# Per-layer embedding projection moved from split float32r products to direct fp32 matmuls on the raw weight slot

A Trainium2 kernel in raw Bass, reviewed for correctness before it was run.

## The reference

~~~python
import math
import jax, jax.numpy as jnp
from jax import lax
import numpy as np
D_MODEL = 1024
BATCH = 1
SEQ = 256
DEPTH = 4
N_MIXERS = 3
N_A = (DEPTH + 2) // 3
N_B = (DEPTH + 1) // 3
N_C = DEPTH // 3
CONV_WIDTH = 3
RET_HEADS = 4
RET_DK = D_MODEL // RET_HEADS
RET_DV = 2 * RET_DK
RET_VDIM = RET_HEADS * RET_DV
RET_CHUNK = 128
ROPE_BASE = 10000.0
SGU_HALF = 3 * D_MODEL
SGU_GROUPS = 4
SGU_GD = SGU_HALF // SGU_GROUPS
SGU_CHUNK = 128
N_EXPERTS = 16
N_GROUPS = 4
EXPERTS_PER_GROUP = N_EXPERTS // N_GROUPS
TOP_K = 2
D_EXPERT = D_MODEL // 2
PLE_DIM = 256
ALPHA = (2 * DEPTH) ** 0.25
BETA = (8 * DEPTH) ** -0.25
LN_EPS = 1e-5
kernel_name = "hybrid_conv_retention_sgu_moe_deepnorm"
def _layer_norm(x, g, b):
    xf = x.astype(jnp.float32)
    mu = jnp.mean(xf, axis=-1, keepdims=True)
    xc = xf - mu
    var = jnp.mean(xc * xc, axis=-1, keepdims=True)
    return (xc * lax.rsqrt(var + LN_EPS) * g + b).astype(x.dtype)
def _short_conv_mixer(x, w_in, conv_w, w_out):
    bch = x @ w_in
    b_gate, c_gate, h = jnp.split(bch, 3, axis=-1)
    z = c_gate * h
    zc = lax.conv_general_dilated(
        z, conv_w[:, None, :].astype(z.dtype),
        window_strides=(1,), padding=[(CONV_WIDTH - 1, 0)],
        dimension_numbers=("NWC", "WIO", "NWC"),
        feature_group_count=D_MODEL)
    return (b_gate * zc) @ w_out
def _rotary(t, cos, sin):
    t1, t2 = jnp.split(t, 2, axis=-1)
    return jnp.concatenate([t1 * cos - t2 * sin, t2 * cos + t1 * sin], axis=-1)
def _retention_mixer(x, w_in, w_out):
    bsz, seq, _ = x.shape
    n_chunks = seq // RET_CHUNK
    proj = x @ w_in
    q, k, v, g = jnp.split(proj, [D_MODEL, 2 * D_MODEL, 2 * D_MODEL + RET_VDIM], axis=-1)
    q = q.astype(jnp.float32).reshape(bsz, seq, RET_HEADS, RET_DK)
    k = k.astype(jnp.float32).reshape(bsz, seq, RET_HEADS, RET_DK) * (RET_DK ** -0.5)
    v = v.astype(jnp.float32).reshape(bsz, seq, RET_HEADS, RET_DV)
    pos = jnp.arange(seq, dtype=jnp.float32)
    inv_freq = 1.0 / (ROPE_BASE ** jnp.linspace(0.0, 1.0, RET_DK // 2, dtype=jnp.float32))
    ang = pos[:, None] * inv_freq[None, :]
    cos = jnp.cos(ang)[:, None, :]
    sin = jnp.sin(ang)[:, None, :]
    q = _rotary(q, cos, sin)
    k = _rotary(k, cos, sin)
    def to_chunks(t):
        return t.reshape(bsz, n_chunks, RET_CHUNK, RET_HEADS, -1).transpose(1, 0, 3, 2, 4)
    qc, kc, vc = to_chunks(q), to_chunks(k), to_chunks(v)
    log_gamma = jnp.log(1.0 - 2.0 ** (-5.0 - jnp.arange(RET_HEADS, dtype=jnp.float32)))
    idx = jnp.arange(RET_CHUNK, dtype=jnp.float32)
    diff = idx[:, None] - idx[None, :]
    decay_mask = jnp.where(diff >= 0,
                           jnp.exp(log_gamma[:, None, None] * jnp.maximum(diff, 0.0)), 0.0)
    q_decay = jnp.exp(log_gamma[:, None] * (idx[None, :] + 1.0))
    k_decay = jnp.exp(log_gamma[:, None] * (RET_CHUNK - 1.0 - idx[None, :]))
    chunk_decay = jnp.exp(log_gamma * RET_CHUNK)
    scores = jnp.einsum("nbhcd,nbhsd->nbhcs", qc, kc) * decay_mask[None, None]
    inner = jnp.einsum("nbhcs,nbhse->nbhce", scores, vc)
    def step(state, inp):
        q_i, k_i, v_i = inp
        cross = jnp.einsum("bhcd,bhde->bhce", q_i, state) * q_decay[None, :, :, None]
        state = state * chunk_decay[None, :, None, None] + jnp.einsum(
            "bhcd,bhce->bhde", k_i * k_decay[None, :, :, None], v_i)
        return state, cross
    state0 = jnp.zeros((bsz, RET_HEADS, RET_DK, RET_DV), jnp.float32)
    _, cross = lax.scan(step, state0, (qc, kc, vc))
    o = (inner + cross).transpose(1, 0, 3, 2, 4).reshape(bsz, seq, RET_HEADS, RET_DV)
    mu = jnp.mean(o, axis=-1, keepdims=True)
    oc = o - mu
    o = oc * lax.rsqrt(jnp.mean(oc * oc, axis=-1, keepdims=True) + LN_EPS)
    o = o.reshape(bsz, seq, RET_VDIM).astype(x.dtype)
    return (jax.nn.silu(g) * o) @ w_out
def _sgu_mixer(x, w_in, ln_g, ln_b, w_s, b_s, w_out):
    bsz, seq, _ = x.shape
    n_chunks = seq // SGU_CHUNK
    z = jax.nn.gelu(x @ w_in, approximate=False)
    u, v = jnp.split(z, 2, axis=-1)
    v = _layer_norm(v, ln_g, ln_b).reshape(bsz, n_chunks, SGU_CHUNK, SGU_GROUPS, SGU_GD)
    causal = jnp.tril(jnp.ones((SGU_CHUNK, SGU_CHUNK), w_s.dtype))
    ws = w_s * causal[None]
    vs = jnp.einsum("gts,bnsgd->bntgd", ws, v) + b_s.T[None, None, :, :, None]
    return (u * vs.reshape(bsz, seq, SGU_HALF)) @ w_out
def _moe(h, router_w, router_b, w_gate, w_up, w_down):
    bsz, seq, d = h.shape
    hf = h.reshape(bsz * seq, d)
    scores = jax.nn.sigmoid((hf @ router_w).astype(jnp.float32))
    sel = scores + router_b.astype(jnp.float32)
    grp = lax.top_k(sel.reshape(-1, N_GROUPS, EXPERTS_PER_GROUP), 2)[0].sum(-1)
    g_idx = jnp.argmax(grp, axis=-1)
    in_group = (jnp.arange(N_EXPERTS) // EXPERTS_PER_GROUP)[None, :] == g_idx[:, None]
    _, e_idx = lax.top_k(jnp.where(in_group, sel, -jnp.inf), TOP_K)
    w = jnp.take_along_axis(scores, e_idx, axis=-1)
    w = w / jnp.sum(w, axis=-1, keepdims=True)
    combine = jnp.sum(jax.nn.one_hot(e_idx, N_EXPERTS, dtype=jnp.float32) * w[..., None],
                      axis=1).astype(h.dtype)
    y = jnp.zeros_like(hf)
    for e in range(N_EXPERTS):
        he = jax.nn.silu(hf @ w_gate[e]) * (hf @ w_up[e])
        y = y + combine[:, e:e + 1] * (he @ w_down[e])
    return y.reshape(bsz, seq, d)
def setup_inputs(seed: int = 0) -> dict:
    key = jax.random.key(seed)
    ks = jax.random.split(key, 24)
    def nrm(k, shape, scale):
        return jax.random.normal(k, shape, jnp.float32) * scale
    return {
        "x": nrm(ks[0], (BATCH, SEQ, D_MODEL), 1.0),
        "p": nrm(ks[1], (DEPTH, BATCH, SEQ, PLE_DIM), 1.0),
        "a_w_in": nrm(ks[2], (N_A, D_MODEL, 3 * D_MODEL), D_MODEL ** -0.5),
        "a_conv_w": nrm(ks[3], (N_A, CONV_WIDTH, D_MODEL), CONV_WIDTH ** -0.5),
        "a_w_out": nrm(ks[4], (N_A, D_MODEL, D_MODEL), D_MODEL ** -0.5 * BETA),
        "b_w_in": nrm(ks[5], (N_B, D_MODEL, 2 * D_MODEL + 2 * RET_VDIM), D_MODEL ** -0.5),
        "b_w_out": nrm(ks[6], (N_B, RET_VDIM, D_MODEL), RET_VDIM ** -0.5 * BETA),
        "c_w_in": nrm(ks[7], (N_C, D_MODEL, 2 * SGU_HALF), D_MODEL ** -0.5),
        "c_ln_g": 1.0 + nrm(ks[8], (N_C, SGU_HALF), 0.02),
        "c_ln_b": nrm(ks[9], (N_C, SGU_HALF), 0.02),
        "c_w_s": nrm(ks[10], (N_C, SGU_GROUPS, SGU_CHUNK, SGU_CHUNK), 0.5 * SGU_CHUNK ** -0.5),
        "c_b_s": 1.0 + nrm(ks[11], (N_C, SGU_GROUPS, SGU_CHUNK), 0.1),
        "c_w_out": nrm(ks[12], (N_C, SGU_HALF, D_MODEL), SGU_HALF ** -0.5 * BETA),
        "router_w": nrm(ks[13], (D_MODEL, N_EXPERTS), D_MODEL ** -0.5),
        "router_b": nrm(ks[14], (N_EXPERTS,), 0.01),
        "moe_w_gate": nrm(ks[15], (DEPTH, N_EXPERTS, D_MODEL, D_EXPERT), D_MODEL ** -0.5),
        "moe_w_up": nrm(ks[16], (DEPTH, N_EXPERTS, D_MODEL, D_EXPERT), D_MODEL ** -0.5),
        "moe_w_down": nrm(ks[17], (DEPTH, N_EXPERTS, D_EXPERT, D_MODEL), D_EXPERT ** -0.5 * BETA),
        "ln_g": 1.0 + nrm(ks[18], (DEPTH, 2, D_MODEL), 0.02),
        "ln_b": nrm(ks[19], (DEPTH, 2, D_MODEL), 0.02),
        "ple_w_proj": nrm(ks[20], (DEPTH, PLE_DIM, D_MODEL), PLE_DIM ** -0.5),
        "ple_w_gate": nrm(ks[21], (DEPTH, D_MODEL, D_MODEL), D_MODEL ** -0.5),
        "ple_b_gate": nrm(ks[22], (DEPTH, D_MODEL), 0.02),
    }
def reference(x, p, a_w_in, a_conv_w, a_w_out, b_w_in, b_w_out, c_w_in, c_ln_g, c_ln_b,
              c_w_s, c_b_s, c_w_out, router_w, router_b, moe_w_gate, moe_w_up, moe_w_down,
              ln_g, ln_b, ple_w_proj, ple_w_gate, ple_b_gate):
    for i in range(DEPTH):
        mixer, slot = i % N_MIXERS, i // N_MIXERS
        if mixer == 0:
            mix = _short_conv_mixer(x, a_w_in[slot], a_conv_w[slot], a_w_out[slot])
        elif mixer == 1:
            mix = _retention_mixer(x, b_w_in[slot], b_w_out[slot])
        else:
            mix = _sgu_mixer(x, c_w_in[slot], c_ln_g[slot], c_ln_b[slot],
                             c_w_s[slot], c_b_s[slot], c_w_out[slot])
        x = _layer_norm(ALPHA * x + mix, ln_g[i, 0], ln_b[i, 0])
        ffn = _moe(x, router_w, router_b, moe_w_gate[i], moe_w_up[i], moe_w_down[i])
        x = _layer_norm(ALPHA * x + ffn, ln_g[i, 1], ln_b[i, 1])
        emb = p[i] @ ple_w_proj[i]
        gate = jax.nn.sigmoid(x @ ple_w_gate[i] + ple_b_gate[i])
        x = x + gate * emb
    return x
_drawn_inputs = setup_inputs
def setup_inputs(seed=0):
    import zlib
    import numpy as np
    out = dict(_drawn_inputs(seed))
    spreads = {}
    factors = {'c_ln_g': 26.394, 'c_ln_b': 22.346, 'ple_b_gate': 3.499}
    for name, (base, spread) in spreads.items():
        noise = np.random.default_rng([zlib.crc32(name.encode()), seed]).standard_normal(out[name].shape)
        drawn = base * np.exp(spread * noise) if base else spread * noise
        out[name] = __import__('jax').numpy.asarray(drawn.astype(out[name].dtype))
    for name, factor in factors.items():
        out[name] = (out[name] * factor).astype(out[name].dtype)
    return out
~~~

## The kernel before

This version passed the check below.

Parts that the change does not touch are left out, as marked.

~~~python
import numpy as np
import concourse.bass as bass
from concourse import mybir
from contextlib import ExitStack
P = 128
D = 1024
SEQ = 256
T = SEQ // P
DEPTH = 4
KD = D // P
NB = 512
HEADS, DK, DV = 4, 256, 512
VD = HEADS * DV
SGU, SGROUPS = 3 * D, 4
SGD = SGU // SGROUPS
SVB = SGD // 2
NE, NG, EPG = 16, 4, 4
FE = D // 2
PLE = 256
NBLK = NG + 1
ALPHA = float((2 * DEPTH) ** 0.25)
LN_EPS = 1e-5
RING = 6
HIGH = 4
SLOT = 4 * NB
W_SLOTS_EXPERT = 6
W_SLOTS_GROUP = EPG * W_SLOTS_EXPERT
MIXER_SLOTS = {0: (2 * 3 * D // NB, 4), 1: (2 * (2 * D + 2 * VD) // NB, 2 * VD // NB),
# ... lines 29 to 63 left out
def build(nc, A, out):
    F = mybir.dt.float32
    FR = mybir.dt.float32r
    I32 = mybir.dt.int32
    ALU = mybir.AluOpType
    ACT = mybir.ActivationFunctionType
    X = mybir.AxisListType.X
    starts = slot_starts()
    ctx = ExitStack()
    with ctx:
        def sb(name, *shape, dt=F):
            return ctx.enter_context(nc.sbuf_tensor(name, [P, *shape], dt))
        def sem(name):
            return ctx.enter_context(nc.semaphore(name))
        WORK = 18432
# ... lines 79 to 126 left out
        psum = ctx.enter_context(nc.psum_tensor("psum", [P, 8, NB], F))
# ... lines 128 to 138 left out
        rg = view(8192, T * VD, "p (t n) -> p t n", t=T)
        turned = [view(12288 + D * i, D, "p (h n) -> p h n", h=2 * HEADS) for i in range(3)]
        qkT = view(12288, 2 * KD * SEQ, "p (a j n) -> p a j n", a=2, j=KD)
        sT = view(16384, HEADS * 3 * P, "p (h n) -> p h n", h=HEADS)
        rot = view(17920, T * DK, "p (t a n) -> p t a n", t=T, a=2)
        oT = pair(0, 12288, VD // P * SEQ, "p (j n) -> p j n", j=VD // P)
        su = view(0, T * SGU, "p (t n) -> p t n", t=T)
        sv = view(6144, T * SGU, "p (t n) -> p t n", t=T)
        c_ln = view(12288, 2 * SGU, "p (a n) -> p a n", a=2)
        uvT = [view(12288, T * SGU, "p (j t n) -> p j t n", of=work_r, t=T, n=P),
               view(6144, T * SGU, "p (t j n) -> p j t n", of=work_r, t=T, n=P)]
        pick = view(0, T * NBLK * P, "p (t n) -> p t n", t=T)
        place = view(1280, NBLK * SEQ, "p (b n) -> p b n", of=work_r, b=NBLK)
        xg = pair(2560, 3584, KD * P, "p (j n) -> p j n", j=KD)
        y = pair(4608, 9728, NBLK * D, "p (b n) -> p b n", b=NBLK)
        hid = view(14848, 2 * FE, "p (a n) -> p a n", a=2)
        hT = pair(15872, 16896, 2 * FE, "p (a j n) -> p a j n", a=2, j=4)
        logitsT = view(2560, SEQ, "p n -> p n")
        cmp1, cmp2 = [view(a, T * NG * 16, "p (r i j) -> p r i j", i=4, j=4) for a in (2816, 2944)]
        ple = view(0, T * D, "p (t n) -> p t n", t=T)
        sgu_w = emb[:, 0, 0:512].rearrange("p (g s) -> p g s", g=SGROUPS)
        sgu_wT = emb[:, 0, 512:1024].rearrange("p (g s) -> p g s", g=SGROUPS)
        decay = emb[:, 0, :].rearrange("p (h n) -> p h n", h=HEADS)
        p_in = emb[:, 1, 0:T * PLE].rearrange("p (t n) -> p t n", t=T)
        pT = [emb_r[:, D + 512 * i:D + 512 * (i + 1)].rearrange("p (j n) -> p j n", j=2) for i in (1, 0)]
        s_const = sem("constants_loaded")
        s_x = [sem(f"x_loaded{t}") for t in range(T)]
        s_ident = sem("identity_loaded")
        hi_ready, lo_ready = sem("hi_ready"), sem("lo_ready")
        rw_zeroed, logitsT_in_psum, logitsT_ready = (sem("rw_zeroed"), sem("logitsT_in_psum"),
                                                     sem("logitsT_ready"))
        rw_hi_ready, rw_ready = sem("rw_hi_ready"), sem("rw_ready")
        xt_hi = sem("xt_hi")
        pt_hi, xg_hi, ht_hi, y_hi = sem("pt_hi"), sem("xg_hi"), sem("ht_hi"), sem("y_hi")
        oT_hi = sem("oT_hi")
        s_ones, comb_ready = sem("ones_set"), sem("comb_ready")
        slot_full = [sem(f"slot_full{i}") for i in range(RING)]
        weights_used = sem("weights_used")
        xt_in_psum, xt_ready = sem("xt_in_psum"), sem("xt_ready")
        x_tile_ready = sem("x_tile_ready")
        mix_done, mix_read = sem("mix_done"), sem("mix_read")
        dve_step = sem("dve_step")
        p_loaded, lnp_loaded, bg_loaded = sem("p_loaded"), sem("lnp_loaded"), sem("bg_loaded")
        pt_in_psum, pt_ready = sem("pt_in_psum"), sem("pt_ready")
        logits_done, score_ready = sem("logits_done"), sem("score_ready")
        emb_in_psum, emb_ready = sem("emb_in_psum"), sem("emb_ready")
        ghot_ready, rank_in_psum = sem("ghot_ready"), sem("rank_in_psum")
        flag_ready, pick_ready = sem("flag_ready"), sem("pick_ready")
        xg_in_psum, xg_ready = sem("xg_in_psum"), sem("xg_ready")
        cg_in_psum, cg_ready = sem("cg_in_psum"), sem("cg_ready")
        place_in_psum, y_banks_free = sem("place_in_psum"), sem("y_banks_free")
        sig_ready, silu_ready, h_ready = sem("sig_ready"), sem("silu_ready"), sem("h_ready")
        ht_in_psum, ht_ready = sem("ht_in_psum"), sem("ht_ready")
        ffn_done = sem("ffn_done")
        ple_done, ple_arg, ple_sig = sem("ple_done"), sem("ple_arg"), sem("ple_sig")
        proj_in_psum = [sem(f"proj_in_psum{i}") for i in range(DEPTH)]
        proj_ready = [sem(f"proj_ready{i}") for i in range(DEPTH)]
        z_ready = {i: sem(f"z_ready{i}") for i in range(0, DEPTH, 3)}
# ... lines 197 to 212 left out
        OV = ["full", "split_hi", "split_lo", "ht_hi", "y_hi", "used", "sig", "silu", "h", "ht_in_psum", "ht", "y_saved"]
        ov = [{n: sem(f"over_{n}{i}") for n in OV} for i in range(DEPTH)]
        N_CONST = 9
        block = ctx.enter_context(nc.Block())
        def wait_block(eng, L, b, t, tile0):
            if t == 0:
                eng.wait_ge(tile0, b + 1)
            else:
                eng.wait_ge(weights_used, starts[L][0] + 2 * (b + 1))
        def wait_rows(eng, L, t, tile0, count, end):
            if t == 0:
                eng.wait_ge(tile0, count)
            else:
                eng.wait_ge(weights_used, end)
        def group_jobs(q):
            return [(2 * q + i, t) for t in range(T) for i in range(2)]
        def expert_slots(L, i):
            return starts[L][2] + 2 * (i + 1)
        GATE_AT, UP_AT, LAST_AT = (0, 2, 5, 8), (1, 3, 6, 9), 11
        @block.sync
        def _(sp):
            def load(n, src):
                if n >= RING:
                    sp.wait_ge(weights_used, n - RING + 1)
                sp.dma_start(raw[:, n % RING, :], src).then_inc(slot_full[n % RING], 16)
            def load_columns(n, w, order):
                v = w.rearrange("(p j) n -> p j n", j=KD)
                for b in order:
                    for half in range(2):
                        if n >= RING:
                            sp.wait_ge(weights_used, n - RING + 1)
                        sp.dma_start(raw[:, n % RING, :].rearrange("p (j n) -> p j n", j=4),
                                     v[:, 4 * half:4 * half + 4, b * NB:(b + 1) * NB]
                                     ).then_inc(slot_full[n % RING], 16)
                        n += 1
                        if n == 2:
# ... lines 249 to 254 left out
            for L in range(DEPTH):
# ... lines 256 to 277 left out
                with sp.Fori(0, NG) as g:
                    for i, (w, e) in enumerate(order):
                        for half in range(2):
                            k = n_exp + 2 * i + half
                            sp.wait_ge(weights_used, k - RING + 1 + W_SLOTS_GROUP * g)
                            sp.dma_start(raw[:, k % RING, :], w[g, e, :, half * SLOT:(half + 1) * SLOT]
                                         ).then_inc(slot_full[k % RING], 16)
                v = A["ple_w_gate"][L].rearrange("(p j) n -> p (j n)", j=KD)
                for i in range(4):
# ... lines 287 to 289 left out
                with sp.If(crowded > 0):
                    group = sp.value_load(flag[0:1, 0:1], min_val=1, max_val=NG)
                    sp.wait_ge(weights_used, n_gate)
                    sp.wait_ge(lo_ready, n_gate + 4)
                    for e in range(EPG):
                        if e:
# ... lines 296 to 348 left out
        def _(pe):
# ... lines 350 to 353 left out
            def slot(n):
                pe.wait_ge(lo_ready, n + 1)
                return quarters(n)
            def product(out, lhs, rhs, start, stop):
                mm(out, lhs[0], rhs[0], start=start, stop=False)
                mm(out, lhs[0], rhs[1], start=False, stop=False)
                return mm(out, lhs[1], rhs[0], start=False, stop=stop)
            def part(v, *at):
                return [a[at] for a in v]
            ALL = slice(None)
# ... lines 364 to 385 left out
            def project_slot(L, q, t, i):
# ... lines 387 to 396 left out
                if t == 1:
                    last.then_inc(weights_used, 1)
                elif half == 1:
                    last.then_inc(proj_in_psum[L], 1)
# ... lines 401 to 404 left out
            def first_group(L):
# ... lines 406 to 414 left out
                turned_tile(3 * L, 1)
                pe.wait_ge(pt_ready, L + 1)
                if L % 3 == 2:
                    pe.wait_ge(sw_ready, 1)
                for i in range(4):
                    project_slot(L, 0, 1, i)
            def rows_slot(n, count, lhs, q, t, i, done):
# ... lines 422 to 427 left out
                if t == 1:
                    last.then_inc(weights_used, 1)
                elif s == count - 1:
                    last.then_inc(done, 1)
            xv = [a[:, :, :] for a in xT]
            def tiled(v):
                return [a.rearrange("p j (t n) -> p j t n", t=T) for a in v]
            def rows_group(n, count, lhs, q, t, done):
                for i in range(min(4, count)):
                    rows_slot(n, count, lhs, q, t, i, done)
# ... lines 438 to 470 left out
            def retention_mixer(L):
# ... lines 472 to 532 left out
                pe.wait_ge(oT_ready, 8)
                rows_group(n, 8, tiled(oT), 1, 0, mix_done)
                last_group(L, n, 8, tiled(oT), 1)
            def sgu_mixer(L):
                n = starts[L][0] + 24
                def spatial(m):
                    for k in range(4 * m, 4 * m + 4):
# ... lines 540 to 545 left out
                        elif m:
                            pe.wait_ge(uv_ready, k - 3)
                        mm(psum[:, 4 + k % 4, 0:SVB], sgu_wT[:, b // 2, :], sv[:, c, b * SVB:(b + 1) * SVB],
                           start=True, stop=True).then_inc(vs_in_psum, 1)
                def turn(m):
# ... lines 551 to 561 left out
                            spatial(0)
                        elif (q, t) == (5, 0):
                            spatial(1)
                pe.wait_ge(proj_ready[L], 24)
                turn(0)
                for q in range(2):
                    pe.wait_ge(mt_ready[L], 4 * (q + 1))
                    rows_group(n, 12, uvT, q, 0, mix_done)
                    spatial(q + 2)
                    for i in range(4):
                        if i == 3:
                            turn(q + 1)
                        rows_slot(n, 12, uvT, q, 1, i, mix_done)
                pe.wait_ge(mt_ready[L], 12)
                rows_group(n, 12, uvT, 2, 0, mix_done)
                last_group(L, n, 12, uvT, 2)
            def route(L):
                def logits(t):
                    for i in range(2):
                        for j in range(KD):
                            last = mm(psum[:, 4, t * P:(t + 1) * P], rw_pad[:, j, :],
                                      xT[i][:, j, t * P:(t + 1) * P],
                                      start=i == 0 and j == 0, stop=i == 1 and j == KD - 1)
                    return last
                pe.wait_ge(rw_ready, 1)
                turned_tile(3 * L + 1, 0)
                logits(0)
                rows_group(starts[L][1], 1, tiled(pT), 0, 0, emb_in_psum)
                pe.wait_ge(mix_read, L + 1)
                rows_group(starts[L][1], 1, tiled(pT), 0, 1, emb_in_psum)
                transpose_tile(3 * L + 1, 1)
                turned_tile(3 * L + 1, 1)
                logits(1).then_inc(logitsT_in_psum, 1)
                pe.wait_ge(logitsT_ready, L + 1)
                for t in range(T):
                    last = mm(psum[:, 6, t * NE:(t + 1) * NE], logitsT[:, t * P:(t + 1) * P], fold[:, :],
                              start=True, stop=True)
                last.then_inc(logits_done, 1)
                mm(psum[:, 5, 0:8], ones[:, :], small[:, 24:32], start=True, stop=False)
                pe.wait_ge(ghot_ready, L + 1)
                mm(psum[:, 5, 4:8], ones[:, :], ghot[:, 0, :], start=False, stop=False)
                mm(psum[:, 5, 0:8], before[:, :], ghot[:, :, :], start=False, stop=True
                   ).then_inc(rank_in_psum, 1)
                mm(psum[:, 7, 0:4], ones[:, :], ghot[:, 0, :], start=True, stop=False)
                mm(psum[:, 7, 0:4], ones[:, :], ghot[:, 1, :], start=False, stop=True
                   ).then_inc(rank_in_psum, 1)
            def gather(block):
                for q in range(2):
                    for i in range(4):
                        for t in range(T):
                            v = x[:, t, :].rearrange("p (c j) -> p j c", j=KD)
                            last = mm(psum[:, q, i * P:(i + 1) * P], v[:, 4 * q + i, :],
                                      pick[:, t, bass.ts(block, P)], start=t == 0, stop=t == T - 1)
                    last.then_inc(xg_in_psum, 1)
# ... lines 616 to 630 left out
            def put_back(b, t, c, start, stop):
                for i in range(2):
                    last = mm(psum[:, 2 * t + c, :], place[:, b, t * P:(t + 1) * P],
                              y[i][:, b, c * NB:(c + 1) * NB], start=start and i == 0, stop=stop and i == 1)
                return last
            def experts(L):
# ... lines 637 to 657 left out
                with pe.Fori(0, NG) as g:
                    def take(i, half):
                        k = n0 + 2 * i + half
                        pe.wait_ge(lo_ready, k + 1 + W_SLOTS_GROUP * g)
                        return quarters(k)
                    def pass_wide(i, bank):
                        wide(bank, take(i, 0), 0).then_inc(weights_used, 1)
                        wide(bank, take(i, 1), 1).then_inc(weights_used, 1)
                    def pass_turn(e):
                        pe.wait_ge(h_ready, EPG * (NG * L) + e + 1 + EPG * g)
                        turn_hidden(e).then_inc(ht_in_psum, 1)
                    def pass_down(i, e, half):
                        if half == 0:
                            pe.wait_ge(ht_ready, EPG * NG * L + e + 1 + EPG * g)
                        if e == 0 and half == 0:
                            pe.wait_ge(y_banks_free, 11 * L + 3 + 2 * g)
                        down(e, take(i, half), half).then_inc(weights_used, 1)
                    pe.wait_ge(xg_ready, 10 * L + 2 + 2 * g)
                    pass_wide(0, 0)
# ... lines 677 to 705 left out
                with pe.If(crowded > 0):
                    o = ov[L]
                    for e in range(EPG):
                        def take(i):
                            k = W_SLOTS_EXPERT * e + i
                            pe.wait_ge(o["split_lo"], k + 1)
                            return (w_hi[:, k % HIGH, :].rearrange("p (j n) -> p j n", j=4),
                                    w_lo[:, k % RING, :].rearrange("p (j n) -> p j n", j=4))
                        if e:
                            pe.wait_ge(o["h"], e)
# ... lines 716 to 730 left out
            for L in range(DEPTH):
                (conv_mixer, retention_mixer, sgu_mixer)[L % 3](L)
                if L == 0:
                    pe.wait_ge(s_const, 16 * N_CONST)
                    pe.wait_ge(s_ones, 1)
                route(L)
                experts(L)
                transpose_tile(3 * L + 2, 0)
                turned_tile(3 * L + 2, 0)
                for i in range(4):
                    if i == 3:
                        transpose_tile(3 * L + 2, 1)
                    rows_slot(starts[L][3], 4, tiled(xv), 0, 0, i, ple_done)
                turned_tile(3 * L + 2, 1)
                for i in range(4):
                    if i == 3 and L + 1 < DEPTH:
                        transpose_tile(3 * L + 3, 0)
                    rows_slot(starts[L][3], 4, tiled(xv), 0, 1, i, ple_done)
        @block.scalar
        def _(act):
            split = [0]
            def copy(dst, src, func=ACT.Copy):
                return nc.scalar.activation(dst, src, func)
            def quad(bank):
                return psum[:, bank, :].rearrange("p (j n) -> p j n", j=4)
            def split_slot(n, later=0, arrivals=0):
                act.wait_ge(slot_full[n % RING], 16 * (n // RING + 1) + arrivals)
                if n >= HIGH:
                    act.wait_ge(weights_used, n - HIGH + 1 + later)
                copy(w_hi[:, n % HIGH, :], raw[:, n % RING, :]).then_inc(hi_ready, 1)
            def split_behind(used):
                while split[0] < min(used + HIGH, starts[-1][3] + 4):
                    split_slot(split[0])
                    split[0] += 1
            def save_tile(k, t):
                for q in range(2):
                    act.wait_ge(xt_in_psum, 4 * k + 2 * t + q + 1)
                    copy(xT[0][:, 4 * q:4 * q + 4, t * P:(t + 1) * P], quad(4 + 2 * t + q)).then_inc(xt_hi, 1)
            def save_group(L, q, save):
                n = starts[L][0] + 4 * q
                split_behind(n)
                for b, t in group_jobs(q):
                    wait_block(act, L, b, t, proj_in_psum[L])
                    save(b, t, psum[:, 2 * t + b % 2, :]).then_inc(proj_ready[L], 1)
                    if t:
                        split_behind(n + 2 * (b % 2 + 1))
            def first_group(L, save):
                n = starts[L][0]
                split_behind(n)
                save_tile(3 * L, 1)
                act.wait_ge(pt_in_psum, L + 1)
                copy(pT[0], psum[:, 2, :].rearrange("p (j n) -> p j n", j=2)).then_inc(pt_hi, 1)
                if L % 3 == 2:
                    act.wait_ge(sw_in_psum, 1)
                    copy(sgu_wT, quad(3)).then_inc(sw_ready, 1)
                save_group(L, 0, save)
            def conv_mixer(L):
                n = starts[L][0]
                def save(b, t, bank):
                    b = (b + 2) % 6
                    return copy(bch[:, t, b * NB:(b + 1) * NB], bank)
                first_group(L, save)
                save_group(L, 1, save)
                split_behind(n + 8)
                for k in range(4):
                    act.wait_ge(mt_in_psum[L], k + 1)
                    t, q = divmod(k, 2)
                    copy(zT[:, 4 * q:4 * q + 4, 2 + t * P:2 + (t + 1) * P], quad(4 + k)).then_inc(mt_ready[L], 1)
                act.wait_ge(mt_ready[L], 4)
                act.wait_ge(pad_ready[L], 1)
                if L == 0:
                    act.wait_ge(s_const, 16 * N_CONST)
                for j in range(KD):
                    nc.scalar.activation(conv[:, j, :], zT[:, j, 0:SEQ], ACT.Copy,
                                         scale=conv_w[:, L // 3, 0, j:j + 1]).then_inc(tap_ready[L], 1)
                split_behind(n + 8)
# ... lines 807 to 815 left out
                for k in range(4):
                    t, q = divmod(k, 2)
                    act.wait_ge(conv_ready[L], k + 1)
                    at = (slice(None), slice(4 * q, 4 * q + 4), bass.ts(t, P))
                    copy(gT[0][at], bT[at]).then_inc(conv_hi[L], 1)
            def retention_mixer(L):
                def save(b, t, bank):
# ... lines 823 to 890 left out
            def save_gather(first):
                for q in range(2):
                    act.wait_ge(xg_in_psum, first + q)
                    copy(xg[0][:, 4 * q:4 * q + 4, :], quad(q)).then_inc(xg_hi, 1)
            def save_embedding(L, t):
                wait_rows(act, L, t, emb_in_psum, L + 1, starts[L][2])
                for c in range(2):
                    copy(emb[:, t, c * NB:(c + 1) * NB], psum[:, 2 * t + c, :]).then_inc(emb_ready, 1)
            def route(L):
                act.wait_ge(logitsT_in_psum, L + 1)
# ... lines 901 to 909 left out
            def experts(L):
                n0, s0 = EPG * NG * L, starts[L][2]
                with act.Fori(0, NG) as g:
                    def sigmoid(e):
                        act.wait_ge(weights_used, expert_slots(L, GATE_AT[e]) + W_SLOTS_GROUP * g)
                        copy(hid[:, e % 2, :], psum[:, e % 2 * 2, :], ACT.Sigmoid).then_inc(sig_ready, 1)
                    def save_hT(e):
                        act.wait_ge(ht_in_psum, n0 + e + 1 + EPG * g)
                        copy(hT[0][:, e % 2, :, :], quad(4)).then_inc(ht_hi, 1)
                    for m in range(W_SLOTS_GROUP):
                        if m in (1, 5, 11, 17):
# ... lines 921 to 923 left out
                        if m == 23:
                            act.wait_ge(weights_used, expert_slots(L, LAST_AT) + W_SLOTS_GROUP * g)
                            for c in range(2):
                                copy(y[0][:, g, c * NB:(c + 1) * NB], psum[:, 6 + c, :]).then_inc(y_hi, 1)
                        split_slot(s0 + m + HIGH, W_SLOTS_GROUP * g, 16 * (W_SLOTS_GROUP // RING) * g)
                        if m == 19:
# ... lines 930 to 933 left out
                with act.If(crowded > 0):
                    o = ov[L]
                    for e in range(EPG):
                        act.wait_ge(o["full"], 16 * W_SLOTS_EXPERT * (e + 1))
                        if e == 0:
                            act.wait_ge(lo_ready, starts[L][3] + 4)
                        for k in range(W_SLOTS_EXPERT * e, W_SLOTS_EXPERT * (e + 1)):
                            if k >= HIGH:
                                act.wait_ge(o["used"], k - HIGH + 1)
                            copy(w_hi[:, k % HIGH, :], raw[:, k % RING, :]).then_inc(o["split_hi"], 1)
                        act.wait_ge(o["used"], W_SLOTS_EXPERT * e + 2)
                        copy(hid[:, e % 2, :], psum[:, 0, :], ACT.Sigmoid).then_inc(o["sig"], 1)
                        act.wait_ge(o["ht_in_psum"], e + 1)
                        copy(hT[0][:, e % 2, :, :], quad(4)).then_inc(o["ht_hi"], 1)
                    act.wait_ge(o["used"], W_SLOTS_GROUP)
                    for c in range(2):
                        copy(y[0][:, NG, c * NB:(c + 1) * NB], psum[:, 6 + c, :]).then_inc(o["y_hi"], 1)
                    act.wait_ge(o["full"], 16 * (W_SLOTS_GROUP + 4))
                    for k in range(starts[L][3], starts[L][3] + 4):
                        copy(w_hi[:, k % HIGH, :], raw[:, k % RING, :]).then_inc(o["split_hi"], 1)
            save_tile(0, 0)
            for L in range(DEPTH):
# ... lines 956 to 972 left out
                        if L + 1 < DEPTH:
                            save_tile(3 * L + 3, 0)
                    act.wait_ge(ple_arg, 2 * L + t + 1)
                    copy(ple[:, t, :], ple[:, t, :], ACT.Sigmoid).then_inc(ple_sig, 1)
        @block.vector
        def _(dve):
            steps = [0]
            def step(ins):
                steps[0] += 1
                ins.then_inc(dve_step, 1)
            def link(ins, beside=None):
                step(ins)
                done = steps[0]
                if beside is not None:
                    beside()
                dve.wait_ge(dve_step, done)
            tt, ts, stt = nc.vector.tensor_tensor, nc.vector.tensor_scalar, nc.vector.scalar_tensor_tensor
            split = [0]
            def rest(lo, whole, hi):
                return tt(lo, whole, hi.bitcast(F), ALU.subtract)
            def quad(bank):
                return psum[:, bank, :].rearrange("p (j n) -> p j n", j=4)
            def split_slot(n, later=0):
                dve.wait_ge(hi_ready, n + 1 + later)
                rest(w_lo[:, n % RING, :], raw[:, n % RING, :], w_hi[:, n % HIGH, :]).then_inc(lo_ready, 1)
            def split_behind(used):
                while split[0] < min(used + HIGH, starts[-1][3] + 4):
                    split_slot(split[0])
                    split[0] += 1
            def save_tile(k, t):
                for q in range(2):
                    dve.wait_ge(xt_hi, 4 * k + 2 * t + q + 1)
                    at = (slice(None), slice(4 * q, 4 * q + 4), bass.ts(t, P))
                    rest(xT[1][at], quad(4 + 2 * t + q), xT[0][at]).then_inc(xt_ready, 1)
            def residual(t, bank0):
                for c in range(2):
                    xs = x[:, t, c * NB:(c + 1) * NB]
                    step(stt(xs, xs, ALPHA, psum[:, bank0 + 2 * t + c, :], ALU.mult, ALU.add))
            def moments(parts, beside=None):
                m = len(parts)
                mv, var, sq, rstd = nmv[:, 0:m, :], nvar[:, 0:m], nsq[:, 0:m], nrstd[:, 0:m]
                jobs = iter(() if beside is None else [lambda i=i: beside(i) for i in range(2)])
                for i, v in enumerate(parts):
                    step(nc.vector.bn_aggr(nmv[:, i, :], v))
                dve.wait_ge(dve_step, steps[0])
                link(ts(var, mv[:, :, 1], LN_EPS, -0.5, ALU.add, ALU.mult), next(jobs, None))
                link(ts(rstd.bitcast(I32), var.bitcast(I32), -0.5,
                        float(0x5F3759DF - (1 << 22) - (1 << 30)), ALU.mult, ALU.add), next(jobs, None))
                for _ in range(3):
                    if m == 1:
                        link(stt(sq, rstd, var, rstd, ALU.mult, ALU.mult))
                    else:
                        link(tt(sq, rstd, rstd, ALU.mult))
                        link(tt(sq, sq, var, ALU.mult))
                    link(stt(rstd, sq, 1.5, rstd, ALU.add, ALU.mult))
                return [(nmv[:, i, 0:1], nrstd[:, i:i + 1]) for i in range(m)]
            def first_group(L):
                n = starts[L][0]
                split_behind(n)
                save_tile(3 * L, 1)
                dve.wait_ge(pt_hi, L + 1)
                rest(pT[1], psum[:, 2, :].rearrange("p (j n) -> p j n", j=2), pT[0]).then_inc(pt_ready, 1)
                split_behind(n + 4)
            def layer_norm(t, k, banks_read=None):
                ready = steps[0]
                for c in range(2):
                    dve.wait_ge(dve_step, ready - 1 + c)
                    step(nc.vector.bn_stats(stats[:, t, c, :], x[:, t, c * NB:(c + 1) * NB]))
                dve.wait_ge(dve_step, steps[0])
                if banks_read is not None:
                    dve.sem_inc(banks_read, 1)
                dve.wait_ge(lnp_loaded, 32 * (k + 1))
                def subtract_mean(i):
                    cols = slice(i * NB, (i + 1) * NB)
                    step(stt(x[:, t, cols], x[:, t, cols], nmv[:, 0, 0:1], ln_par[:, 0, cols],
                             ALU.subtract, ALU.mult))
                [(_, rstd)] = moments([stats[:, t, 0:2, :]], subtract_mean)
                dve.wait_ge(dve_step, steps[0])
                stt(x[:, t, :], x[:, t, :], rstd, ln_par[:, 1, :], ALU.mult, ALU.add
                    ).then_inc(x_tile_ready, 1)
            def conv_mixer(L):
                n = starts[L][0]
                nc.vector.memset(zT[:, :, 0:2], 0.0).then_inc(pad_ready[L], 1)
                first_group(L)
                split_behind(n + 5)
                for t in range(T):
# ... lines 1059 to 1080 left out
                for k in range(4):
                    t, q = divmod(k, 2)
                    at = (slice(None), slice(4 * q, 4 * q + 4), bass.ts(t, P))
                    dve.wait_ge(mt_in_psum[L], 4 + k + 1)
                    tt(bT[at], quad(4 + k), conv[at], ALU.mult).then_inc(conv_ready[L], 1)
                    if k % 2:
                        for q in range(2):
                            dve.wait_ge(conv_hi[L], 2 * t + q + 1)
                            at = (slice(None), slice(4 * q, 4 * q + 4), bass.ts(t, P))
                            rest(gT[1][at], bT[at], gT[0][at]).then_inc(gT_ready[L], 1)
                split_behind(n + 12)
                if L == 0:
                    dve.wait_ge(rw_hi_ready, 1)
                    rest(rw_pad[:, :, NE:2 * NE], rw[:, :, :], rw_pad[:, :, 0:NE]).then_inc(rw_ready, 1)
            def rotary(L, t, step):
                v = qk[:, t, :].rearrange("p (h a n) -> p h a n", h=2 * HEADS, a=2)
# ... lines 1097 to 1105 left out
            def retention_mixer(L):
# ... lines 1107 to 1123 left out
                def save_rest(k):
                    h, c = divmod(k, 2)
                    dve.wait_ge(oT_hi, k + 1)
                    at = (slice(None), slice(4 * h, 4 * h + 4), bass.ts(c, P))
                    rest(oT[1][at], quad(4 + k % 4), oT[0][at]).then_inc(oT_ready, 1)
                def normalize(first):
                    jobs = range(first, first + 4)
# ... lines 1131 to 1167 left out
            def sgu_mixer(L):
# ... lines 1169 to 1198 left out
                def save_uvT(m):
                    for k in range(4 * m, 4 * m + 4):
                        s, t = divmod(k, 2)
                        dve.wait_ge(uv_hi, k + 1)
                        at = (slice(None), slice(4 * s, 4 * s + 4), t)
                        rest(uvT[1][at], quad(4 + k % 4), uvT[0][at]).then_inc(mt_ready[L], 1)
                dve.wait_ge(v_ready, 12)
                dve.wait_ge(proj_ready[L], 20)
# ... lines 1207 to 1217 left out
            def route(L):
                TG = T * NG
# ... lines 1220 to 1272 left out
            def save_gather(first):
                for q in range(2):
                    dve.wait_ge(xg_hi, first + q)
                    at = (slice(None), slice(4 * q, 4 * q + 4))
                    rest(xg[1][at], quad(q), xg[0][at]).then_inc(xg_ready, 1)
            def experts(L):
                n0, s0 = EPG * NG * L, starts[L][2]
# ... lines 1280 to 1288 left out
                with dve.Fori(0, NG) as g:
                    def hidden(e):
# ... lines 1291 to 1294 left out
                        dve.wait_ge(silu_ready, k)
                        dve.wait_ge(weights_used, expert_slots(L, UP_AT[e]) + W_SLOTS_GROUP * g)
                        stt(s, psum[:, e % 2 * 2 + 1, :], cg[:, bass.ds(4 * g + e, 1)], s,
                            ALU.mult, ALU.mult).then_inc(h_ready, 1)
                    def save_hT(e):
                        dve.wait_ge(ht_hi, n0 + e + 1 + EPG * g)
                        rest(hT[1][:, e % 2, :, :], quad(4), hT[0][:, e % 2, :, :]).then_inc(ht_ready, 1)
                    for m in range(W_SLOTS_GROUP):
                        if m in (3, 7, 13, 19):
# ... lines 1304 to 1306 left out
                        if m == 23:
                            for c in range(2):
                                cols = slice(c * NB, (c + 1) * NB)
                                dve.wait_ge(y_hi, 2 * NG * L + c + 1 + 2 * g)
                                rest(y[1][:, g, cols], psum[:, 6 + c, :], y[0][:, g, cols]
                                     ).then_inc(y_banks_free, 1)
# ... lines 1313 to 1318 left out
                with dve.If(crowded > 0):
                    o = ov[L]
                    for e in range(EPG):
# ... lines 1322 to 1330 left out
                        stt(s, psum[:, 1, :], cg[:, 4 * NG + e:4 * NG + e + 1], s,
                            ALU.mult, ALU.mult).then_inc(o["h"], 1)
                        dve.wait_ge(o["ht_hi"], e + 1)
                        rest(hT[1][:, e % 2, :, :], quad(4), hT[0][:, e % 2, :, :]).then_inc(o["ht"], 1)
                    for c in range(2):
                        cols = slice(c * NB, (c + 1) * NB)
                        dve.wait_ge(o["y_hi"], c + 1)
                        rest(y[1][:, NG, cols], psum[:, 6 + c, :], y[0][:, NG, cols]).then_inc(o["y_saved"], 1)
                    for i, k in enumerate(range(starts[L][3], starts[L][3] + 4)):
                        dve.wait_ge(o["split_hi"], W_SLOTS_GROUP + i + 1)
# ... lines 1341 to 1385 left out
def kernel(**inputs):
# ... lines 1387 to 1392 left out
    for name, a in arrays.items():
        feed[f"in_{name}"] = a
        aps[name] = nc.dram_tensor(f"in_{name}", a.shape, mybir.dt.from_np(a.dtype), kind="ExternalInput").ap()
    out = nc.dram_tensor("out", (1, SEQ, D), mybir.dt.float32, kind="ExternalOutput").ap()
# ... lines 1397 to 1400 left out
~~~

## The change

The embedding projection `p[i] @ ple_w_proj[i]` no longer needs its operands split into high and low float32r parts. The PE multiplies an fp32 `pT` by the raw weight slot directly, in 64-row halves, so ScalarE and VectorE skip the two split passes over that slot and the second save of `pT`. Both engines still advance `hi_ready` and `lo_ready` for the slot, so the slot numbering of the weight ring stays unchanged.

~~~diff
--- before.py
+++ after.py
@@ -159,18 +159,19 @@
         sgu_w = emb[:, 0, 0:512].rearrange("p (g s) -> p g s", g=SGROUPS)
         sgu_wT = emb[:, 0, 512:1024].rearrange("p (g s) -> p g s", g=SGROUPS)
         decay = emb[:, 0, :].rearrange("p (h n) -> p h n", h=HEADS)
         p_in = emb[:, 1, 0:T * PLE].rearrange("p (t n) -> p t n", t=T)
-        pT = [emb_r[:, D + 512 * i:D + 512 * (i + 1)].rearrange("p (j n) -> p j n", j=2) for i in (1, 0)]
+        pT = emb[:, 1, 512:1024].rearrange("p (j n) -> p j n", j=2)
+        proj_slots = {at[1] for at in starts}
         s_const = sem("constants_loaded")
         s_x = [sem(f"x_loaded{t}") for t in range(T)]
         s_ident = sem("identity_loaded")
         hi_ready, lo_ready = sem("hi_ready"), sem("lo_ready")
         rw_zeroed, logitsT_in_psum, logitsT_ready = (sem("rw_zeroed"), sem("logitsT_in_psum"),
                                                      sem("logitsT_ready"))
         rw_hi_ready, rw_ready = sem("rw_hi_ready"), sem("rw_ready")
         xt_hi = sem("xt_hi")
-        pt_hi, xg_hi, ht_hi, y_hi = sem("pt_hi"), sem("xg_hi"), sem("ht_hi"), sem("y_hi")
+        xg_hi, ht_hi, y_hi = sem("xg_hi"), sem("ht_hi"), sem("y_hi")
         oT_hi = sem("oT_hi")
         s_ones, comb_ready = sem("ones_set"), sem("comb_ready")
         slot_full = [sem(f"slot_full{i}") for i in range(RING)]
         weights_used = sem("weights_used")
@@ -582,14 +583,26 @@
                             last = mm(psum[:, 4, t * P:(t + 1) * P], rw_pad[:, j, :],
                                       xT[i][:, j, t * P:(t + 1) * P],
                                       start=i == 0 and j == 0, stop=i == 1 and j == KD - 1)
                     return last
+                n_proj = starts[L][1]
+                w_proj = raw[:, n_proj % RING, :].rearrange("p (j c n) -> p j c n", j=2, c=2)
+                def embed(t):
+                    pe.wait_ge(lo_ready, n_proj + 1)
+                    for j in range(2):
+                        for c in range(2):
+                            for h in range(2):
+                                rows = slice(h * 64, (h + 1) * 64)
+                                tokens = slice(t * P + h * 64, t * P + (h + 1) * 64)
+                                last = mm(psum[rows, 2 * t + c, :], pT[:, j, tokens], w_proj[:, j, c, :],
+                                          start=j == 0, stop=j == 1)
+                    return last
                 pe.wait_ge(rw_ready, 1)
                 turned_tile(3 * L + 1, 0)
                 logits(0)
-                rows_group(starts[L][1], 1, tiled(pT), 0, 0, emb_in_psum)
+                embed(0).then_inc(emb_in_psum, 1)
                 pe.wait_ge(mix_read, L + 1)
-                rows_group(starts[L][1], 1, tiled(pT), 0, 1, emb_in_psum)
+                embed(1).then_inc(weights_used, 1)
                 transpose_tile(3 * L + 1, 1)
                 turned_tile(3 * L + 1, 1)
                 logits(1).then_inc(logitsT_in_psum, 1)
                 pe.wait_ge(logitsT_ready, L + 1)
@@ -754,8 +767,11 @@
             def quad(bank):
                 return psum[:, bank, :].rearrange("p (j n) -> p j n", j=4)
             def split_slot(n, later=0, arrivals=0):
                 act.wait_ge(slot_full[n % RING], 16 * (n // RING + 1) + arrivals)
+                if n in proj_slots:
+                    act.sem_inc(hi_ready, 1)
+                    return
                 if n >= HIGH:
                     act.wait_ge(weights_used, n - HIGH + 1 + later)
                 copy(w_hi[:, n % HIGH, :], raw[:, n % RING, :]).then_inc(hi_ready, 1)
             def split_behind(used):
@@ -778,9 +794,9 @@
                 n = starts[L][0]
                 split_behind(n)
                 save_tile(3 * L, 1)
                 act.wait_ge(pt_in_psum, L + 1)
-                copy(pT[0], psum[:, 2, :].rearrange("p (j n) -> p j n", j=2)).then_inc(pt_hi, 1)
+                copy(pT, psum[:, 2, :].rearrange("p (j n) -> p j n", j=2)).then_inc(pt_ready, 1)
                 if L % 3 == 2:
                     act.wait_ge(sw_in_psum, 1)
                     copy(sgu_wT, quad(3)).then_inc(sw_ready, 1)
                 save_group(L, 0, save)
@@ -993,8 +1009,11 @@
             def quad(bank):
                 return psum[:, bank, :].rearrange("p (j n) -> p j n", j=4)
             def split_slot(n, later=0):
                 dve.wait_ge(hi_ready, n + 1 + later)
+                if n in proj_slots:
+                    dve.sem_inc(lo_ready, 1)
+                    return
                 rest(w_lo[:, n % RING, :], raw[:, n % RING, :], w_hi[:, n % HIGH, :]).then_inc(lo_ready, 1)
             def split_behind(used):
                 while split[0] < min(used + HIGH, starts[-1][3] + 4):
                     split_slot(split[0])
@@ -1029,10 +1048,8 @@
             def first_group(L):
                 n = starts[L][0]
                 split_behind(n)
                 save_tile(3 * L, 1)
-                dve.wait_ge(pt_hi, L + 1)
-                rest(pT[1], psum[:, 2, :].rearrange("p (j n) -> p j n", j=2), pT[0]).then_inc(pt_ready, 1)
                 split_behind(n + 4)
             def layer_norm(t, k, banks_read=None):
                 ready = steps[0]
                 for c in range(2):
~~~

## The check

The check is the build for the chip, then a run in the instruction-level simulator with its race detector on. The run must end, and the outputs must be finite and agree with the reference within bounds. The ways it can end:

A. it passes
B. a data race: two accesses to the same memory (SBUF, PSUM or DRAM) that nothing orders, a PSUM bank conflict among them
C. a semaphore race: a wait that different increments can meet, or an increment or clear that is not ordered with a wait and can change what the wait sees
D. deadlock or hang: instructions wait on each other for ever, whether the build finds the cycle, the simulator stops, or the run times out
E. NaN or inf turns up in an output or on the way
F. wrong values: finite, but they differ from the reference by more than the check allows
G. a read of memory that was never written or still holds another tile's data, or an access out of bounds
H. the build refuses the kernel: no space, an operand or instruction that the hardware rules do not allow, or a check of the builder such as low-precision accumulation
I. the chip stops the program with an error

## The review, before the run

**Embedding matmuls.** `raw[:, n_proj % RING, :]` holds 2048 floats and splits as j=2, c=2, n=512. That appears to be the old quarter order, judging from how `ple_w_gate` is laid out. `pT[:, j, tokens]` is [128, 64] and the output is 64 partitions by one full bank, at start partition 0 or 64. Both are legal column tiles.

**Written-bits.** The two halves open groups in one bank at once, but in quadrants 0-1 and 2-3. The Trainium skill's PSUM page clears bits per bank and quadrant, so the `start=j == 0` of one half does not disturb the other.

**`pT`.** It occupies the bytes of the old `pT[0]`, `emb[:, 1, 512:1024]`. ACT writes it and increments `pt_ready`. PE waits for `pt_ready` at L + 1 in `first_group`, before reusing bank 2 and long before `embed`. `save_embedding(L, 1)` overwrites it only after `weights_used` reaches `starts[L][2]`, which `embed(1)` supplies. Safe.

**Raw slot lifetime.** The load of slot n+6 waits for `weights_used` at n+1, after `embed(1)`. PE's first read follows DMA, `slot_full`, `hi_ready`, `lo_ready`. Safe.

**Counts.** `embed(0)` gives one `emb_in_psum` and `embed(1)` one `weights_used`, as before. Each projection slot still adds one to `hi_ready` and `lo_ready`. With layers starting at 0, 117, 250 and 387, the projection slots are 16, 149, 286 and 403. The loop bodies pass s0+4 to s0+27, so no trip takes the new branch. No deadlock is visible.

**Numerics.** fp32 is at least as exact as the three float32r products.

**Least trusted place: the two `sem_inc` calls in `split_slot`.** Until now every `hi_ready` increment rode on an ACT copy and fired at its completion. For the projection slot ACT now runs:

`act.wait_ge(slot_full[n % RING], ...)`
`act.sem_inc(hi_ready, 1)`

The Trainium skill's PSUM page says that semaphore operations execute on the sequencer, which waits only for earlier instructions to be dispatched. So the increment for slot 16 can land while the copy of slot 15 is in flight. DVE's wait for slot 15 is `hi_ready >= 16`. It can be met by fifteen copies plus the `sem_inc`, instead of sixteen copies. `rest` would then read `w_hi[:, 3, :]` while ACT still writes it.

The early return also skips `act.wait_ge(weights_used, n - HIGH + 1 + later)`. For slot 16 that was `weights_used >= 13`. That wait held ACT until PE's t=1 pass that releases slot 12. The remaining `slot_full` wait does not replace it: the load of slot 16 needs only `weights_used >= 11`.

Each projection slot lies a multiple of four past its layer's start, and it follows the last output-weight slot in the ring. Timing can expose the overlap. In layer 1 the projection load may start at three used output slots, while the copy before it starts at four.

DVE has the same shape on `lo_ready`: `rest` of slot n-1 may be in flight when `dve.sem_inc(lo_ready, 1)` runs. A preceding wait on `mix_done` may cover that in omitted lines.

The existing `dve.sem_inc(banks_read, 1)` follows `dve.wait_ge(dve_step, steps[0])`, so there the earlier work is known to be complete. The new calls have no such wait. The design passes only if omitted ACT lines wait on something after the previous split, or if the detector treats a sequencer increment as completing in engine order.

Chances: A 0.36, B 0.10, C 0.44, D 0.01, E 0.01, F 0.03, G 0.01, H 0.03, I 0.01.

Forecast: C

## The result

The version failed with a semaphore race.

~~~text
SemaphoreRace: DVE (I-10851) waits for semaphore $104 hi_ready >= 16, which can be met by Activation (I-8940) (incremented it to 16) and also by Activation (I-8942) (incremented it to 17): on hardware the wait may pass after either.
~~~

## The repair

A later version passed the same check. Against the failing version:

~~~diff
--- before.py
+++ after.py
@@ -155,19 +155,20 @@
         hT = pair(15872, 16896, 2 * FE, "p (a j n) -> p a j n", a=2, j=4)
         logitsT = view(2560, SEQ, "p n -> p n")
         cmp1, cmp2 = [view(a, T * NG * 16, "p (r i j) -> p r i j", i=4, j=4) for a in (2816, 2944)]
         ple = view(0, T * D, "p (t n) -> p t n", t=T)
         sgu_w = emb[:, 0, 0:512].rearrange("p (g s) -> p g s", g=SGROUPS)
         sgu_wT = emb[:, 0, 512:1024].rearrange("p (g s) -> p g s", g=SGROUPS)
         decay = emb[:, 0, :].rearrange("p (h n) -> p h n", h=HEADS)
         p_in = emb[:, 1, 0:T * PLE].rearrange("p (t n) -> p t n", t=T)
         pT = emb[:, 1, 512:1024].rearrange("p (j n) -> p j n", j=2)
-        proj_slots = {at[1] for at in starts}
+        proj_slots = [at[1] for at in starts]
+        passed = sb("passed", 2, DEPTH)
         s_const = sem("constants_loaded")
         s_x = [sem(f"x_loaded{t}") for t in range(T)]
         s_ident = sem("identity_loaded")
         hi_ready, lo_ready = sem("hi_ready"), sem("lo_ready")
         rw_zeroed, logitsT_in_psum, logitsT_ready = (sem("rw_zeroed"), sem("logitsT_in_psum"),
                                                      sem("logitsT_ready"))
         rw_hi_ready, rw_ready = sem("rw_hi_ready"), sem("rw_ready")
         xt_hi = sem("xt_hi")
         xg_hi, ht_hi, y_hi = sem("xg_hi"), sem("ht_hi"), sem("y_hi")
@@ -763,19 +764,20 @@
         def _(act):
             split = [0]
             def copy(dst, src, func=ACT.Copy):
                 return nc.scalar.activation(dst, src, func)
             def quad(bank):
                 return psum[:, bank, :].rearrange("p (j n) -> p j n", j=4)
             def split_slot(n, later=0, arrivals=0):
                 act.wait_ge(slot_full[n % RING], 16 * (n // RING + 1) + arrivals)
                 if n in proj_slots:
-                    act.sem_inc(hi_ready, 1)
+                    at = proj_slots.index(n)
+                    copy(passed[:, 0, at:at + 1], ident[:, 0:1]).then_inc(hi_ready, 1)
                     return
                 if n >= HIGH:
                     act.wait_ge(weights_used, n - HIGH + 1 + later)
                 copy(w_hi[:, n % HIGH, :], raw[:, n % RING, :]).then_inc(hi_ready, 1)
             def split_behind(used):
                 while split[0] < min(used + HIGH, starts[-1][3] + 4):
                     split_slot(split[0])
                     split[0] += 1
             def save_tile(k, t):
@@ -1005,19 +1007,20 @@
             tt, ts, stt = nc.vector.tensor_tensor, nc.vector.tensor_scalar, nc.vector.scalar_tensor_tensor
             split = [0]
             def rest(lo, whole, hi):
                 return tt(lo, whole, hi.bitcast(F), ALU.subtract)
             def quad(bank):
                 return psum[:, bank, :].rearrange("p (j n) -> p j n", j=4)
             def split_slot(n, later=0):
                 dve.wait_ge(hi_ready, n + 1 + later)
                 if n in proj_slots:
-                    dve.sem_inc(lo_ready, 1)
+                    at = proj_slots.index(n)
+                    nc.vector.tensor_copy(passed[:, 1, at:at + 1], ident[:, 0:1]).then_inc(lo_ready, 1)
                     return
                 rest(w_lo[:, n % RING, :], raw[:, n % RING, :], w_hi[:, n % HIGH, :]).then_inc(lo_ready, 1)
             def split_behind(used):
                 while split[0] < min(used + HIGH, starts[-1][3] + 4):
                     split_slot(split[0])
                     split[0] += 1
             def save_tile(k, t):
                 for q in range(2):
                     dve.wait_ge(xt_hi, 4 * k + 2 * t + q + 1)
~~~

## Which parts matter

Each of these was run through the same check:

- only the part of the repair at lines 164 to 164 (from `proj_slots = {at[1] for at in starts}`) of the failing version: failed with a semaphore race, as before
- the repair without its part at lines 772 to 772 (from `act.sem_inc(hi_ready, 1)`) of the failing version: failed with a semaphore race, as before
- the repair without its part at lines 1014 to 1014 (from `dve.sem_inc(lo_ready, 1)`) of the failing version: passed the check

## Why

The fault is the early return that the change put into ACT's `split_slot`:

`if n in proj_slots:`
`act.sem_inc(hi_ready, 1)`

Layer 0 uses `MIXER_SLOTS` of 12 and 4, so its embedding slot is number 16. Slots count from 0 and each adds one to `hi_ready`. Slot 15's copy is therefore the sixteenth increment and slot 16's bare `act.sem_inc` is the seventeenth. These are the two increments the message names, "incremented it to 16" and "incremented it to 17". DVE's wait comes from `dve.wait_ge(hi_ready, n + 1 + later)` with n = 15, in front of the `rest` that reads `w_hi[:, 3, :]`.

Before the change, every `hi_ready` increment in the printed code rode on an ACT `copy`, so counts and finished copies came in one order. The bare increment is attached to no engine work, and in `split_slot` the one wait before it is for `slot_full` of its own slot. That wait says nothing about the copy of slot 15. By the `load` rule, slot 16's data may be fetched once `weights_used` is 11, while the copy of slot 15 needs 12. The data can thus already be in when that copy is issued.

The failing order is as follows. Fifteen copies have completed and the copy of slot 15 is still running. The sequencer performs the bare increment, and `hi_ready` becomes 16. DVE's wait passes and `rest` reads `w_hi[:, 3, :]` while ACT is still writing it.

The early return also skips `act.wait_ge(weights_used, n - HIGH + 1 + later)`, which would have been 13 for slot 16. That wait would have tied the step to PE's progress. Whether putting it back ahead of the bare increment would be enough is not run.

The repair replaces the ACT increment with

`copy(passed[:, 0, at:at + 1], ident[:, 0:1]).then_inc(hi_ready, 1)`

This is a one-column copy in ACT's own in-order queue. Its increment fires at completion, behind the copy of slot 15, so 16 can again mean only sixteen finished copies. This is a cure, because it restores the ordering that the wait depends on. The copied value serves no purpose.

The runs of parts decide which lines matter. The part at line 164 alone still fails. It only turns `proj_slots` into a list, so that `.index(n)` works, and allocates `passed`. The repair without the ACT line fails with the same race. The repair without the DVE line passes, so `dve.sem_inc(lo_ready, 1)` had no part in this failure. The parts at line 164 and at line 772 together are enough.

The evidence does not settle why the DVE increment is accepted. A wait in lines left out above may order it after the preceding `rest`. It also does not show whether the later embedding slots would have been reported too, since the message names only one wait.

## On a chip

Yes, it could do harm on a chip: DVE could subtract stale contents of `w_hi[:, 3, :]` from slot 15's raw weights, and the products would then silently use a wrong low part. This rests on the code and on the Trainium skill, page "PSUM — Partial Sum Buffer", which says that a sequencer-only increment waits for earlier engine instructions to be dispatched, not completed. No run shown was on a chip, and how often the timing would expose it is not known.

## The review in hindsight

The review forecast C and named the failing wait in advance: "DVE's wait for slot 15 is `hi_ready >= 16`. It can be met by fifteen copies plus the `sem_inc`, instead of sixteen copies." The tool reported exactly that wait.

The deciding step was to ask what each increment is attached to, rather than only whether the totals match. The totals did match. The review then checked whether the remaining `slot_full` wait could stand in for the skipped `weights_used` wait. It showed with 11 against 13 that it could not. The contrast with `dve.sem_inc(banks_read, 1)`, which follows a wait on `dve_step`, was also sound.

It put "the two `sem_inc` calls" together as the least trusted place. The runs separate them: only the ACT call fails the check. The review did allow that a wait in omitted lines might cover the DVE call, so this is no real flaw.

## What to carry to other kernels

When a change removes an engine instruction but keeps its semaphore count with a bare increment, check what orders that increment after the same engine's previous increment on that semaphore. Matching totals are not enough, because an earlier wait can be met by the bare increment while the instruction it stands for is still running. Look for either an engine instruction of the same in-order queue that carries the count at its completion, or a wait or an explicit drain before the increment that shows the earlier work complete. Check also which waits an early return skips.
